# A change to a kernel

A Trainium2 kernel in Tile. Each change is traced through the code before it is run; then its result is given, and at the end why.

## The inputs

From the reference program:

~~~python
D_MODEL = 2048
BATCH = 1
SEQ = 256
DEPTH = 2
N_EVEN = (DEPTH + 1) // 2
N_ODD = DEPTH // 2
NORM_EPS = 1e-6
NEG_INF = -1e30
ROPE_THETA = 10000.0
D_FF = 4 * D_MODEL
NSA_HEADS = 8
NSA_KV_HEADS = 2
NSA_GROUP = NSA_HEADS // NSA_KV_HEADS
NSA_DH = 128
CMP_LEN = 32
CMP_STRIDE = 16
SLC_LEN = 64
SLC_TOPN = 16
WIN = 512
Q_BLOCK = 128
SLC_FORCE = 1e4
NSA_W = NSA_HEADS * NSA_DH
NSA_KV_W = NSA_KV_HEADS * NSA_DH
NSA_COLS = NSA_W + 6 * NSA_KV_W + 3 * NSA_HEADS
RW_HEADS = 16
RW_DH = 64
RW_W = RW_HEADS * RW_DH
RW_DECAY_LORA = 96
RW_A_LORA = 96
RW_G_LORA = 256
RW_LNX_EPS = 64e-5
RW_COLS = 3 * RW_W + RW_DECAY_LORA + RW_A_LORA + RW_G_LORA
LRU_W = 1024
LRU_BLOCKS = 8
LRU_BW = LRU_W // LRU_BLOCKS
CONV_W = 4
LRU_C = 8.0
HG_HEADS = 8
HG_DK = 128
HG_DV = 128
HG_KW = HG_HEADS * HG_DK
HG_VW = HG_HEADS * HG_DV
HG_CHUNK = 64
EVEN_COLS = NSA_COLS + RW_COLS
ODD_COLS = 2 * LRU_W + 2 * HG_KW + 2 * HG_VW
MIX_EVEN = NSA_W + RW_W
MIX_ODD = LRU_W + HG_VW
~~~

The reference program's inputs, by name, type and shape:

~~~text
x: float32 [1, 256, 2048]
norm_mix: float32 [2, 2048]
norm_mlp: float32 [2, 2048]
w_ff1: float32 [2, 2048, 8192]
w_ff2: float32 [2, 8192, 2048]
w_in_a: float32 [1, 2048, 6104]
w_out_a: float32 [1, 2048, 2048]
nsa_qk_gain: float32 [1, 4, 128]
nsa_cmp_w: float32 [1, 2, 32, 128, 128]
nsa_cmp_pe: float32 [1, 2, 32, 128]
rw_mu: float32 [1, 3520]
rw_w0: float32 [1, 1024]
rw_w2: float32 [1, 96, 1024]
rw_a0: float32 [1, 1024]
rw_a2: float32 [1, 96, 1024]
rw_g2: float32 [1, 256, 1024]
rw_k_k: float32 [1, 1024]
rw_k_a: float32 [1, 1024]
rw_r_k: float32 [1, 16, 64]
rw_lnx_w: float32 [1, 1024]
rw_lnx_b: float32 [1, 1024]
w_in_b: float32 [1, 2048, 6144]
w_out_b: float32 [1, 2048, 2048]
lru_conv_w: float32 [1, 4, 1024]
lru_conv_b: float32 [1, 1024]
lru_wa: float32 [1, 8, 128, 128]
lru_ba: float32 [1, 1024]
lru_wx: float32 [1, 8, 128, 128]
lru_bx: float32 [1, 1024]
lru_lambda: float32 [1, 1024]
hg_lb: float32 [2, 1024]
hg_norm: float32 [1, 1024]
~~~

## The kernel

This version passes the check below. Parts that the changes do not touch are left out, as marked.

~~~python
import math
from contextlib import ExitStack
import numpy as np
import concourse.bass as bass
import concourse.tile as tile
from concourse import mybir
from concourse._compat import with_exitstack
F32 = mybir.dt.float32
F32R = mybir.dt.float32r
U32 = mybir.dt.uint32
AF = mybir.ActivationFunctionType
ALU = mybir.AluOpType
AX = mybir.AxisListType
PSUM = bass.MemoryType.PSUM
DRAM = bass.MemoryType.DRAM
P = 128
T = 256
D = 2048
KT = D // P
NEG = -1.0e30
EPS = 1e-6
DECAY = -math.exp(-0.5)
SCALE = 128.0 ** -0.5
LN_EXP = "natural_log_exp_and_others"
_PAR = [
# ... lines 26 to 31 left out
_CON = [
# ... lines 33 to 36 left out
def _cols(spec):
    at, out = 0, {}
    for name, n in spec:
        out[name] = (at, at + n)
        at += n
    return out, at
PAR, NPAR = _cols(_PAR)
CON, NCON = _cols(_CON)
HG_LEVELS = (1, 2, 4, 8, 16, 32)
# ... lines 46 to 65 left out
):
    nc = tc.nc
    V, A, M, G = nc.vector, nc.scalar, nc.tensor, nc.gpsimd
    cst = ctx.enter_context(tc.tile_pool(name="cst", bufs=1))
    wraw = ctx.enter_context(tc.tile_pool(name="wraw", bufs=4))
    wspl = ctx.enter_context(tc.tile_pool(name="wspl", bufs=2))
    big = ctx.enter_context(tc.tile_pool(name="big", bufs=4))
    ev = ctx.enter_context(tc.tile_pool(name="ev", bufs=2))
    pmm = ctx.enter_context(tc.tile_pool(name="pmm", bufs=2, space=PSUM))
    pg = ctx.enter_context(tc.tile_pool(name="pg", bufs=2, space=PSUM))
    dram = ctx.enter_context(tc.tile_pool(name="dram", bufs=1, space=DRAM))
    par = cst.tile([P, NPAR], F32, name="par")
    con = cst.tile([P, NCON], F32, name="con")
    A.preload_act_table_set(LN_EXP)
    nc.scalar.dma_start(par, params)
    def p_(name, j=None, n=1):
        a, b = PAR[name]
        return par[:, a:b] if j is None else par[:, a + j : a + j + n]
    def c_(name):
        a, b = CON[name]
        return con[:, a:b]
    ident, bones, ones = c_("ident"), c_("bones"), c_("ones")
    epst = cst.tile([P, 4], F32, name="epst")
# ... lines 89 to 93 left out
    def bank(name, tag="ga"):
        return pg.tile([P, 512], F32, tag=tag, name=name)
    def half_of(pool, name):
        return pool.tile([P, 8, 512], F32R, tag="half", name=name)
    def operand(pool, name):
        return [t[:, k] for t in (half_of(pool, f"{name}_{h}") for h in range(2)) for k in range(8)]
    def load(src, h, name, pool=None):
        raw = (pool or wraw).tile([P, 8, P], F32, tag="raw", name=f"raw_{name}_{h}")
        nc.sync.dma_start(raw, src[:, h * 1024 : (h + 1) * 1024].rearrange("p (b c) -> p b c", c=P))
        return raw
    def split(raw, h, name):
        wh = wspl.tile([P, 8, P], F32R, tag="wh", name=f"wh_{name}_{h}")
        A.copy(wh, raw)
        wl = wspl.tile([P, 8, P], F32R, tag="wl", name=f"wl_{name}_{h}")
        V.tensor_sub(wl, raw, wh)
        return wh, wl
    def stream(src, name, pool=None):
        out = []
        for h in range(2):
            with tc.high_priority():
                out.append(split(load(src, h, name, pool if h else None), h, name))
        return out
    def behind():
        return tc.high_priority(-120)
    def mm3(ps, wh, wl, mv, first, last, folded=False):
        if folded:
            M.matmul(ps[:, :T], wh, mv[:, :T], start=first, stop=False)
            M.matmul(ps[:, :T], wh, mv[:, T:], start=False, stop=False)
        else:
            M.matmul(ps, wh, mv, start=first, stop=False)
        M.matmul(ps[:, :T], wl, mv[:, :T], start=False, stop=last)
    def narrow(name):
        ps = bank(f"nar_{name}")
        tc.keep_in_program_order(M.matmul(ps[:, 0:P], ident[0:64], ident[0:64], start=True, stop=True))
    def unit(src, mv, name, folded=False, tag=None, parts=None, pool=None, part_at=None):
        ps = bank(f"mm_{name}", tag) if tag else pmm.tile([P, 512], F32, tag="mm", name=f"mm_{name}")
        parts = parts or stream(src, name, pool)
        for k in range(KT):
            wh, wl = parts[k // 8]
            if k == part_at:
                M.matmul(ps, wh[:, k % 8], mv[k], start=False, stop=False)
                narrow(name)
                tc.keep_in_program_order(M.matmul(ps[:, :T], wl[:, k % 8], mv[k][:, :T], start=False, stop=False))
                continue
            mm3(ps, wh[:, k % 8], wl[:, k % 8], mv[k], k == 0, k == KT - 1, folded)
        return ps
    def evac(ps, name):
        t = ev.tile([P, T], F32, tag="t", name=f"t_{name}")
        s = ev.tile([P, T], F32, tag="s", name=f"s_{name}")
        with tc.high_priority():
            A.copy(t, ps[:, T:])
            V.tensor_add(s, ps[:, :T], t)
        return s
    def sigmoid(dst, src, bias=0.0):
        V.tensor_scalar(dst, src, bias, -80.0, op0=ALU.add, op1=ALU.max)
        A.activation(dst, dst, AF.Exp, scale=-1.0)
        A.activation(dst, dst, AF.Ln, bias=one_b[: dst.shape[0]])
        A.activation(dst, dst, AF.Exp, scale=-1.0)
    def act_set(name):
        return tc.keep_in_program_order(A.preload_act_table_set(name))
    def split_to(dst, src):
        A.copy(dst[:, :T], src)
        V.tensor_sub(dst[:, T:], src, dst[:, :T])
    def rsqrt_of(dst, src, scale, bias, name, pool):
        l = pool.tile([src.shape[0], src.shape[1]], F32, tag="rsl", name=f"l_{name}", bufs=2 if pool.name == "pn" else 1)
        A.activation(l, src, AF.Ln, bias=bias[: src.shape[0]], scale=scale)
        A.activation(dst, l, AF.Exp, scale=-0.5)
    def prepare(hx, j, x, gain):
        A.activation(hx[j][:, :T], x, AF.Copy, scale=p_(gain, j))
        V.scalar_tensor_tensor(hx[j][:, T:], x, p_(gain, j), hx[j][:, :T], ALU.mult, ALU.subtract)
    def square_sum(acc, j, x, name):
        if j == 0:
            A.activation(acc, x, AF.Square)
            return
        sq = ev.tile([P, T], F32, tag="sq", name=f"sq_{name}_{j}")
        A.activation(sq, x, AF.Square)
        V.tensor_add(acc, acc, sq)
    def rstd_of(acc, name):
        ps = bank(f"ms_{name}")
        M.matmul(ps[:, :T], ones, acc, start=True, stop=True)
        v = ev.tile([P, T], F32, tag="t", name=f"v_{name}")
        V.tensor_scalar(v, ps[:, :T], 1.0 / D, EPS, op0=ALU.mult, op1=ALU.add)
        r0 = ev.tile([P, T], F32, tag="s", name=f"r0_{name}")
        rsqrt_of(r0, v, 1.0, zero_b, name, ev)
        q = ev.tile([P, T], F32, tag="sq", name=f"q_{name}")
        V.tensor_mul(q, r0, r0)
        V.scalar_tensor_tensor(q, q, -0.5, v, ALU.mult, ALU.mult)
        r = ev.tile([P, T], F32, tag="rstd", name=f"rstd_{name}")
        V.scalar_tensor_tensor(r, q, 1.5, r0, ALU.add, ALU.mult)
        return r
    zer = cst.tile([P, 1], F32, name="zer")
    G.memset(zer, 0.0)
    zero_b = zer
    def norm(name):
        acc = ev.tile([P, T], F32, tag="acc", name=f"acc_{name}", bufs=1)
        hx = operand(big, f"hx_{name}")
        return acc, hx
    def touch(acc, hx, j, x, gain, name):
        prepare(hx, j, x, gain)
        square_sum(acc, j, x, name)
    def layer0_mix():
        with ExitStack() as st:
            mx = st.enter_context(tc.tile_pool(name="mx", bufs=1))
            acc, hx = norm("a0")
            rwp_d = dram.tile([P, 8, 4, 512], F32, name="rwp_d")
            pm_d = dram.tile([P, 8, 4, 2, P], F32, name="pm_d")
            wts = mx.tile([P, 8, 4], F32, name="wts", bufs=1)
            z_d = dram.tile([P, 32, 32], F32, name="z_d")
            gate = mx.tile([P, T], F32, name="gate", bufs=1)
            nb = mx.tile([P, 32, 32], F32, name="nb", bufs=1)
            yr = half_of(big, "yr")
            cw = big.tile([P, 4, 8, P], F32, tag="half", name="cw")
            def load_cw(w):
                nc.sync.dma_start(cw.rearrange("p b l e -> p b (l e)"), cmp_w[w].rearrange("b p n -> p b n"))
            with tc.tile_pool(name="pa", bufs=1) as pa:
                xi = [pa.tile([P, 8, T], F32, tag="rwp", name=f"xi_{i}", bufs=2) for i in range(2)]
                raws = []
                first = []
                with tc.high_priority(10**6):
# ... lines 213 to 219 left out
                    def squares(i):
                        sq = pa.tile([P, 4, T], F32, tag="pm", name=f"sq_a0_{i}", bufs=2)
                        A.activation(sq, xi[i // 2][:, 4 * (i % 2) : 4 * (i % 2) + 4], AF.Square)
                        V.tensor_add(sq[:, 0:2], sq[:, 0:2], sq[:, 2:4])
                        if i == 0:
                            V.tensor_add(acc, sq[:, 0], sq[:, 1])
                        else:
                            V.tensor_add(sq[:, 0], sq[:, 0], sq[:, 1])
                            V.tensor_add(acc, acc, sq[:, 0])
                    parts = []
                    for i in range(2):
# ... lines 231 to 236 left out
                    parts = [split(raws[2], 0, "i0_1")]
                    squares(1)
                    parts.append(split(raws[3], 1, "i0_1"))
                    first.append(unit(None, hx, "i0_1", parts=parts))
                    squares(2)
                    squares(3)
                    rstd = rstd_of(acc, "a0")
                first.append(unit(w_in0[2], hx, "i0_2", tag="ga"))
                first.append(unit(w_in0[3], hx, "i0_3", tag="gb"))
                rwkv_a(pa, gate, hx, scaled_by(rstd), rwp_d, pm_d, wts, nb, first, load_cw)
            with tc.tile_pool(name="pb", bufs=1) as pb, tc.tile_pool(name="pn", bufs=1) as pn:
                rw_solve(pb, nb, z_d)
                rwkv_b(pb, rwp_d, pm_d, z_d, wts, yr)
                kv = nsa_keys(pn, mx, hx, scaled_by(rstd), gate, cw, load_cw)
                yn = half_of(big, "yn")
                for j in range(8):
                    nsa_head(pn, mx, hx, scaled_by(rstd), kv, j, yn)
        return [t[:, k] for t in (yn, yr) for k in range(8)]
    def scaled_by(rstd, folded=False):
        def scaled(ps, out, name):
            if folded:
                with tc.high_priority():
                    V.tensor_mul(out, ps[:, :T], rstd)
            else:
                s = evac(ps, name)
                V.tensor_mul(out, s, rstd)
        return scaled
    def rwkv_a(pa, gate, hx, scaled, rwp_d, pm_d, wts, nb, first, load_cw):
        def tl(tag, shape=(P, T), bufs=1, name=None):
            return pa.tile(list(shape), F32, tag=tag, name=name or tag, bufs=bufs)
        def shifted(u, name, mu, out, rows=P):
            ub = tl("ub", (P, T + 1), 3, name=f"ub_{name}")
            G.memset(ub[:, 0:1], 0.0)
            scaled(first[u] if u < 4 else unit(w_in0[u], hx, f"i0_{u}"), ub[:, 1:], name)
            d = tl("d", bufs=2, name=f"d_{name}")
            V.tensor_sub(d[:rows], ub[:rows, 0:T], ub[:rows, 1:])
            V.scalar_tensor_tensor(out[:rows], d[:rows], p_("mu", mu)[:rows], ub[:rows, 1:], ALU.mult, ALU.add)
            return ub
        wl = tl("wl")
        ubw = shifted(0, "wl", 24, wl, 96)
        al = tl("al")
        shifted(1, "al", 25, al, 96)
        th = tl("th")
        sigmoid(gate[96:120], ubw[96:120, 1:])
        act_set("tanh_and_derivative")
        tc.keep_in_program_order(A.activation(th[:96], wl[:96], AF.Tanh))
        act_set(LN_EXP)
        sgl = tl("sgl", (P, 2, T))
        for i in range(2):
            gl = tl("gl", bufs=2, name=f"gl_{i}")
            shifted(2 + i, f"gl{i}", 26 + i, gl)
            sigmoid(sgl[:, i], gl)
        for j in range(8):
            if j == 4:
                load_cw(0)
            bk_ = lambda name: bank(name, ("ga", "gb", "gc")[j % 3])
            rwp = tl("rwp", (P, 4, 512), 2, name=f"rwp_{j}")
            ar = rwp[:, :, 0:128].rearrange("p c (w t) -> p c w t", w=2)
            pm = tl("pm", (P, 4, 2, P), 2, name=f"pm_{j}")
            js = slice(j * P, (j + 1) * P)
            w2j = tl("w2j", (P, P), 2, name=f"w2_{j}")
            nc.scalar.dma_start(w2j[:96], rw_w2[:, js])
            a2j = tl("a2j", (P, P), 2, name=f"a2_{j}")
            nc.scalar.dma_start(a2j[:96], rw_a2[:, js])
            ps = bk_(f"lora_{j}")
            M.matmul(ps[:, :T], w2j[:96], th[:96], start=True, stop=True)
            sg = tl("sg", bufs=2, name=f"sg_{j}")
            sigmoid(sg, ps[:, :T], bias=p_("w0", j))
            ps2 = bk_(f"lora2_{j}")
            M.matmul(ps2[:, :T], a2j[:96], al[:96], start=True, stop=True)
            aa = tl("aa", bufs=2, name=f"aa_{j}")
            sigmoid(aa, ps2[:, :T], bias=p_("a0", j))
            cs = tl("cs", bufs=2, name=f"cs_{j}")
            V.tensor_tensor_scan(cs, c_("reset"), sg, 0.0, ALU.mult, ALU.add)
            wi = tl("wi", name=f"wi_{j}")
            A.activation(wi, cs, AF.Exp, scale=-DECAY)
            w = tl("w", name=f"w_{j}")
            A.activation(w, cs, AF.Exp, scale=DECAY)
            wx = tl("wx", name=f"wx_{j}")
            V.tensor_sub(cs, cs, sg)
            A.activation(wx, cs, AF.Exp, scale=DECAY)
            A.copy(wts[:, j], w.rearrange("p (c t) -> p c t", c=4)[:, :, 63])
            r = tl("r", bufs=2, name=f"r_{j}")
            shifted(4 + 3 * j, f"r{j}", j, r)
            k = tl("k", bufs=2, name=f"k_{j}")
            shifted(5 + 3 * j, f"k{j}", 8 + j, k)
            vb = tl("vb", (P, 64 + T), 2, name=f"vb_{j}")
            G.memset(vb[:, 0:64], 0.0)
            v = vb[:, 64:]
            shifted(6 + 3 * j, f"v{j}", 16 + j, v)
            with behind():
                V.tensor_mul(ar[:, :, 1], r.rearrange("p (c t) -> p c t", c=4), w.rearrange("p (c t) -> p c t", c=4))
                sq = tl("tm", bufs=2, name=f"ksq_{j}")
                A.activation(sq, k, AF.Square, scale=p_("k_k", j))
                pss = bk_(f"kss_{j}")
                M.matmul(pss[:, :T], bones, sq, start=True, stop=True)
                ssm = tl("tm", bufs=2, name=f"ssm_{j}")
                V.tensor_scalar_max(ssm, pss[:, :T], 1e-24)
                rs = tl("rs", name=f"krs_{j}")
                rsqrt_of(rs, ssm, 1.0, zero_b, f"k{j}", pa)
                kkn = tl("kkn", name=f"kkn_{j}")
                V.scalar_tensor_tensor(kkn, k, p_("k_k", j), rs, ALU.mult, ALU.mult)
                V.scalar_tensor_tensor(
                    ar[:, :, 0], kkn.rearrange("p (c t) -> p c t", c=4), -1.0,
                    wx.rearrange("p (c t) -> p c t", c=4), ALU.mult, ALU.mult)
                bk = tl("bk", (P, 4, 2, 64), 2, name=f"bk_{j}")
                wi4 = wi.rearrange("p (c t) -> p c t", c=4)
                V.tensor_mul(kkn, kkn, aa)
                V.tensor_mul(bk[:, :, 0], kkn.rearrange("p (c t) -> p c t", c=4), wi4)
                kf = tl("kf", name=f"kf_{j}")
                V.tensor_scalar(kf, aa, 1.0, p_("k_a", j), op0=ALU.subtract, op1=ALU.mult)
                V.scalar_tensor_tensor(kf, kf, 1.0, k, ALU.add, ALU.mult)
                V.tensor_mul(bk[:, :, 1], kf.rearrange("p (c t) -> p c t", c=4), wi4)
                rk = tl("tm", bufs=2, name=f"rk_{j}")
                V.scalar_tensor_tensor(rk, r, p_("r_k", j), kf, ALU.mult, ALU.mult)
                psb = bk_(f"bon_{j}")
                M.matmul(psb[:, :T], bones, rk, start=True, stop=True)
                bv = tl("kf", name=f"bv_{j}")
                V.tensor_mul(bv, psb[:, :T], v)
                g2j = tl("g2j", (P, 2, P), 2, name=f"g2_{j}")
                nc.scalar.dma_start(g2j, rw_g2[:, :, j * P : (j + 1) * P])
                psg = bk_(f"gg_{j}")
                for i in range(2):
                    M.matmul(psg[:, :T], g2j[:, i], sgl[:, i], start=i == 0, stop=i == 1)
                pg4 = psg[:, :T].rearrange("p (c t) -> p c t", c=4)
                A.activation(rwp[:, :, 448:512], pg4, AF.Copy, scale=p_("lnx_w", j))
                V.scalar_tensor_tensor(
                    rwp[:, :, 384:448], bv.rearrange("p (c t) -> p c t", c=4), p_("lnx_b", j), pg4, ALU.add, ALU.mult)
                ptv = bk_(f"ptv_{j}")
                ptb = bk_(f"ptb_{j}")
                for c in range(4):
                    M.transpose(ptv[:, c * P : (c + 1) * P], vb[:, c * 64 : c * 64 + P], ident)
                    M.transpose(ptb[:, c * P : (c + 1) * P], bk[:, c], ident)
                A.copy(rwp[:, :, 256:384], ptv.rearrange("p (c t) -> p c t", c=4))
                A.copy(rwp[:, :, 128:256], ptb.rearrange("p (c t) -> p c t", c=4))
                pps = [bk_(f"pair_{j}_{q}") for q in range(2)]
                for c in range(4):
                    for q in range(2):
                        hs = slice(q * 64, q * 64 + 64)
                        M.matmul(pps[q][:, c * P : (c + 1) * P], bk[hs, c], ar[hs, c], start=True, stop=True)
                for q in range(2):
                    V.tensor_mul(
                        pm[:, :, q], pps[q].rearrange("p (s t) -> p s t", s=4),
                        c_("pair")[:, None, :].to_broadcast([P, 4, P]))
                G.dma_start(pm_d[:, j], pm)
                for i in range(2):
                    G.dma_start(
                        nb[i * 64 + j * 8 : i * 64 + j * 8 + 8],
                        pm_d[32 * i : 32 * i + 32, j, :, :, 32 * i : 32 * i + 32].rearrange("s c h t -> (c h) s t"))
                G.dma_start(rwp_d[:, j], rwp)
    def rw_solve(pb, nb, z_d):
        for s in range(1, 31):
            n = 31 - s
            tmp = pb.tile([P, 2, T], F32, tag="y", name=f"ztmp_{s}")
            tv = tmp.rearrange("p r t -> p (r t)")[:, : s * n].rearrange("p (r t) -> p r t", t=n)
            V.tensor_mul(
                tv, nb[:, 0:s, s : s + 1].to_broadcast([P, s, n]),
                nb[:, s : s + 1, s + 1 : 32].to_broadcast([P, s, n]))
            V.tensor_add(nb[:, 0:s, s + 1 : 32], nb[:, 0:s, s + 1 : 32], tv)
        G.memset(nb.rearrange("p r t -> p (r t)")[:, 0 : 1024 : 33], 1.0)
        G.dma_start(z_d, nb)
    def rwkv_b(pb, rwp_d, pm_d, z_d, wts, yr):
        def tl(tag, shape, bufs=1, name=None):
            return pb.tile(list(shape), F32, tag=tag, name=name or tag, bufs=bufs)
        inv_ = [tl(f"inv{i}", (P, 8, 64)) for i in range(2)]
        xv_ = [tl(f"xv{i}", (P, 4, P)) for i in range(2)]
        s_ = [tl(f"s{i}", (P, 4, P)) for i in range(2)]
        for t in inv_ + xv_ + s_:
            G.memset(t, 0.0)
        zv = z_d.rearrange("(i j c q) r t -> i c q r j t", i=2, j=8, c=4)
        for c, b in ((c, b) for c in range(4) for b in range(2)):
            inv, xv, s = inv_[b], xv_[b], s_[b]
            js = slice(4 * b, 4 * b + 4)
            n_ = f"{c}_{b}"
            tag = "gb" if b else "ga"
            inv8 = inv.rearrange("p (j q) t -> p j q t", q=2)
            for i in range(2):
                for q in range(2):
                    G.dma_start(inv8[32 * i : 32 * i + 32, :, q, 32 * i : 32 * i + 32], zv[i, c, q, :, js])
            pm = tl("pm", (P, 4, 2, P), 2, name=f"pmc_{n_}")
            G.dma_start(pm, pm_d[:, js, c])
            rw = tl("rw", (P, 4, 512), 2, name=f"rw_{n_}")
            G.dma_start(rw, rwp_d[:, js, c])
            G.memset(rw[0:64, :, 256:384], 0.0)
            pm8 = pm.rearrange("p j q t -> p (j q) t")
            zat = tl("zat", (64, 8, 32), name=f"zat_{n_}")
            V.transpose(zat[0:32], inv[0:32, :, 0:32])
            psh = bank(f"psh_{n_}", tag)
            for n in range(8):
                M.matmul(psh[32:64, n * 32 : (n + 1) * 32], pm8[0:32, n, 32:64], zat[0:32, n], start=True, stop=True)
            A.copy(zat[32:64].rearrange("p n t -> p (n t)"), psh[32:64, 0:256])
            psf = bank(f"psf_{n_}", tag)
            for n in range(8):
                M.matmul(psf[0:32, n * 32 : (n + 1) * 32], zat[32:64, n], inv[32:64, n, 32:64], start=True, stop=True)
            A.copy(inv[0:32, :, 32:64], psf[0:32, 0:256].rearrange("p (n t) -> p n t", n=8))
            ac, rc, uv = rw[:, :, 0:64], rw[:, :, 64:128], rw[:, :, 256:384]
            psx = bank(f"psx_{n_}", tag)
            for r in range(4):
                if c:
                    M.matmul(psx[0:64, r * P : (r + 1) * P], ac[:, r], s[:, r], start=True, stop=False)
                for h in range(2):
                    M.matmul(psx[0:64, r * P + h * 64 : r * P + h * 64 + 64], pm[:, r, h, 0:64],
                             uv[:, r, h * 64 : h * 64 + 64], start=c == 0, stop=c == 0 or h == 1)
            A.copy(xv[0:64].rearrange("p r t -> p (r t)"), psx[0:64])
            psu = bank(f"psu_{n_}", tag)
            for r in range(4):
                for h in range(2):
                    M.matmul(psu[0:64, r * P + h * 64 : r * P + h * 64 + 64], inv[:, 2 * r + h],
                             xv[:, r, h * 64 : h * 64 + 64], start=True, stop=True)
            A.copy(uv[0:64], psu[0:64].rearrange("p (r t) -> p r t", r=4))
            psy = bank(f"psy_{n_}", tag)
            for r in range(4):
                for h in range(2):
                    o = psy[h * 64 : h * 64 + 64, r * 64 : r * 64 + 64]
                    if c:
                        M.matmul(o, s[:, r, h * 64 : h * 64 + 64], rc[:, r], start=True, stop=False)
                    M.matmul(o, uv[:, r, h * 64 : h * 64 + 64], pm[:, r, h, 64:128], start=c == 0, stop=True)
            if c < 3:
                pss = bank(f"pss_{n_}", tag)
                for r in range(4):
                    for h in range(2):
                        M.matmul(pss[h * 64 : h * 64 + 64, r * 64 : r * 64 + 64],
                                 rw[:, r, 128 + h * 64 : 128 + h * 64 + 64], uv[:, r, h * 64 : h * 64 + 64], start=True, stop=True)
                for h in range(2):
                    hs = slice(h * 64, h * 64 + 64)
                    sd, pd = s[hs, :, h * 64 : h * 64 + 64], pss[hs, 0:T].rearrange("p (r t) -> p r t", r=4)
                    if c:
                        V.tensor_add(sd, sd, pd)
                    V.tensor_mul(sd, sd if c else pd, wts[hs, js, c : c + 1].to_broadcast([64, 4, 64]))
            y = tl("yc", (P, T), 2, name=f"y_{n_}")
            A.copy(y, psy[:, 0:T])
            pmn = bank(f"pmn_{n_}", tag)
            M.matmul(pmn[:, 0:T], bones, y, start=True, stop=True)
            V.scalar_tensor_tensor(y, pmn[:, 0:T], -1.0 / 64, y, ALU.mult, ALU.add)
            sq = tl("ysq", (P, T), name=f"ysq_{n_}")
            A.activation(sq, y, AF.Square)
            pvr = bank(f"pvr_{n_}", tag)
            M.matmul(pvr[:, 0:T], bones, sq, start=True, stop=True)
            rs = tl("ysq", (P, T), name=f"yrs_{n_}")
            rsqrt_of(rs, pvr[:, 0:T], 1.0 / 64, eps_ln, f"y{n_}", pb)
            V.tensor_mul(y, y, rs)
            y4 = y.rearrange("p (r t) -> p r t", r=4)
            V.tensor_mul(y4, y4, rw[:, :, 448:512])
            V.tensor_add(y4, y4, rw[:, :, 384:448])
            cs = slice(c * 64, c * 64 + 64)
            A.copy(yr[:, js, cs], y4)
            V.tensor_sub(yr[:, js, T + c * 64 : T + c * 64 + 64], y4, yr[:, js, cs])
    def norm_rope(u, gain, pool, out, cos, sin, tag, name):
        w = u.shape[1]
        def tl(tag):
            return pool.tile([P, w], F32, tag=tag, name=f"{tag}_{name}", bufs=2)
        sq = tl("nsq")
        A.activation(sq, u, AF.Square)
        ps = bank(f"nr_{name}", tag)
        M.matmul(ps[:, 0:w], ones, sq, start=True, stop=True)
        rs = tl("nrs")
        rsqrt_of(rs, ps[:, 0:w], 1.0 / 128, eps_n, name, pool)
        un = tl("nun")
        V.scalar_tensor_tensor(un, u, p_("qk_gain", gain), rs, ALU.mult, ALU.mult)
        V.tensor_mul(rs[64:128], un[0:64], sin[0:64])
        V.tensor_mul(rs[0:64], un[64:128], sin[64:128])
        V.tensor_mul(un, un, cos)
        if len(out.shape) == 3:
            un, rs = (t.rearrange("p (g n) -> p g n", g=out.shape[1]) for t in (un, rs))
        V.tensor_add(out, un, rs)
    def nsa_keys(pn, mx, hx, scaled, gate, cw, load_cw):
        def tl(tag, shape=(P, T), bufs=1, name=None):
            return pn.tile(list(shape), F32, tag=tag, name=name or tag, bufs=bufs)
        gt = tl("gt", (P, 2, 24))
        pgt = bank("gt", "gc")
        for i in range(2):
            M.transpose(pgt[:, 32 * i : 32 * i + 24], gate[96:120, i * P : (i + 1) * P], ident[96:120, 96:120])
        A.copy(gt, pgt[:, 0:64].rearrange("p (i n) -> p i n", i=2)[:, :, 0:24])
        kcat = tl("kcat", (P, 2, 528))
        vt = tl("vt", (P, 2, 2, 2, P))
        vc = tl("vc", (P, 2, P))
        G.memset(vc, 0.0)
        ptcs = [tl(f"ptc{i}") for i in range(2)]
        for ptc in ptcs:
            G.memset(ptc, 0.0)
        us = [mx.tile([P, 2, 16, 16], F32, tag="cmpu", name=f"cmpu_{w}", bufs=2) for w in range(2)]
        for w in range(2):
            for g in range(2):
                n = 28 + 2 * w + g
                scaled(unit(w_in0[n], hx, f"i0_{n}"), us[w][:, g].rearrange("p n l -> p (n l)"), f"cu{w}{g}")
        def compress(w):
            tag = "gc" if w else "gb"
            if w:
                load_cw(w)
            psc = bank(f"cmp_{w}", tag)
            for hf in range(2):
                up = tl("p", (P, 528), 4, name=f"upe_{w}_{hf}")[:, 0:512].rearrange("p (n l) -> p n l", l=16)
                if hf:
                    G.memset(up.rearrange("p (g n) l -> p g n l", g=2)[:, :, 15], 0.0)
                for g in range(2):
                    V.tensor_add(
                        up[:, 16 * g : 16 * g + 16 - hf], us[w][:, g, hf:],
                        p_("pe", w * 32 + hf * 16, 16)[:, None, :].to_broadcast([P, 16 - hf, 16]))
                for b in range(2):
                    for l in range(8):
                        cg = 32 * (l % 4)
                        M.matmul(psc[cg : cg + 32, 0:P], up[:, :, 8 * b + l], cw[:, 2 * hf + b, l],
                                 start=hf == 0 and b == 0 and l < 4, stop=hf == 1 and b == 1 and l >= 4)
            cc = tl("cc", (P, P), 1, name=f"cc_{w}")
            A.copy(cc, psc[:, 0:P])
            if w == 1:
                pv = bank("vcs", tag)
                for g in range(2):
                    M.matmul(pv[0:16, g * P : (g + 1) * P], c_("sum4")[:, 16 * g : 16 * g + 16], cc, start=True, stop=True)
                A.copy(vc[0:16], pv[0:16, 0:T].rearrange("p (g e) -> p g e", g=2))
            else:
                pt = bank("ckt", tag)
                M.matmul(pt[:, 0:32], cc, c_("sum4"), start=True, stop=True)
                norm_rope(pt[:, 0:32], 1, pn, kcat[:, :, 0:16], c_("cropec"), c_("cropes"), tag, "kc")
        for w in range(2):
            if w == 0:
                compress(0)
            for g in range(2):
                u = mx.tile([P, T], F32, tag="nu", bufs=3, name=f"ku_{w}_{g}")
                n = 32 + 4 * w + g
                scaled(unit(w_in0[n], hx, f"i0_{n}"), u, f"ku{w}{g}")
                norm_rope(u, 2 + w, pn, kcat[:, g, 16 + 256 * w : 272 + 256 * w], c_("ropec"), c_("ropes"), "gc" if g else "gb", f"k{w}{g}")
            if w == 0:
                compress(1)
            for g in range(2):
                u = mx.tile([P, T], F32, tag="nu", bufs=3, name=f"vu_{w}_{g}")
                n = 34 + 4 * w + g
                scaled(unit(w_in0[n], hx, f"i0_{n}"), u, f"vu{w}{g}")
                pt = bank(f"vtr_{w}_{g}", "gc" if g else "gb")
                for i in range(2):
                    M.transpose(pt[:, i * P : (i + 1) * P], u[:, i * P : (i + 1) * P], ident)
                A.copy(vt[:, w, g], pt[:, 0:256].rearrange("p (i d) -> p i d", i=2))
        return gt, kcat, vt, vc, ptcs
    def nsa_head(pn, mx, hx, scaled, kv, h, yn):
        gt, kcat, vt, vc, ptcs = kv
        g = h // 4
        tag = "gc" if h % 2 else "gb"
        def tl(tag, shape=(P, T), bufs=1, name=None):
            return pn.tile(list(shape), F32, tag=tag, name=f"{tag}_{h}" if name is None else name, bufs=bufs)
        u = mx.tile([P, T], F32, tag="nu", bufs=3, name=f"qu_{h}")
        scaled(unit(w_in0[40 + h], hx, f"i0_{40 + h}"), u, f"qu{h}")
        q = tl("q", bufs=2)
        norm_rope(u, 0, pn, q, c_("ropec"), c_("ropes"), tag, f"q{h}")
        ps0, ps1 = bank(f"s0_{h}", tag), bank(f"s1_{h}", tag)
        k = kcat[:, g]
        M.matmul(ps0[:, 0:144], q[:, 0:P], k[:, 0:144], start=True, stop=True)
        M.matmul(ps0[:, 144:272], q[:, 0:P], k[:, 272:400], start=True, stop=True)
        M.matmul(ps0[:, 272:288], q[:, P:T], k[:, 0:16], start=True, stop=True)
        M.matmul(ps1, q[:, P:T], k[:, 16:528], start=True, stop=True)
        sc = [(ps0[:, 0:16], ps0[:, 16:144], ps0[:, 144:272]), (ps0[:, 272:288], ps1[:, 0:256], ps1[:, 256:512])]
        zd = c_("zd")
        pts = tl("pts", (P, 2, 3, P), 2)
        ptc = ptcs[h % 2]
        pt0 = bank(f"t0_{h}", tag)
        pp = []
        for i in range(2):
            n = P * (i + 1)
            p = tl("p", (P, 528), 4, name=f"p_{h}_{i}")
            pp.append(p)
            m = tl("mxs", (P, 12), 4, name=f"mxs_{h}_{i}")
            mk = zd[:, 256 - n : 256]
            at = (p[:, 0:16], p[:, 16 : 16 + n], p[:, 16 + n : 16 + 2 * n])
            V.tensor_tensor_reduce(at[0], sc[i][0], c_("cadd")[:, 16 * i : 16 * i + 16], 1.0, NEG, ALU.add, ALU.max, m[:, 0:1])
            for b in (1, 2):
                V.tensor_tensor_reduce(at[b], sc[i][b], mk, 1.0, NEG, ALU.add, ALU.max, m[:, b : b + 1])
            V.tensor_scalar_sub(at[0], at[0], m[:, 0:1])
            V.tensor_scalar_mul(m[:, 4:6], m[:, 1:3], -SCALE)
            for b in range(3):
                A.activation(at[b], at[b], AF.Exp, bias=m[:, 3 + b : 4 + b] if b else 0.0, scale=SCALE,
                             accum_out=m[:, 6 + b : 7 + b])
            V.reciprocal(m[:, 9:12], m[:, 6:9])
            V.tensor_mul(m[:, 9:12], m[:, 9:12], gt[:, i].rearrange("p (b h) -> p b h", h=8)[:, :, h])
            V.scalar_tensor_tensor(at[0], at[0], m[:, 9:10], c_("cmul")[:, 16 * i : 16 * i + 16], ALU.mult, ALU.mult)
            for b in (1, 2):
                V.tensor_scalar_mul(at[b], at[b], m[:, 9 + b : 10 + b])
            M.transpose(pt0[0:80, i * P : (i + 1) * P], p[:, 0:80], ident)
            if i == 0:
                for b in range(2):
                    M.transpose(pt0[:, (2 + b) * P : (3 + b) * P], at[1 + b], ident)
                A.copy(pts[:, :, 0], pt0[:, T:].rearrange("p (b t) -> p b t", b=2))
        A.copy(ptc[0:16], pt0[0:16, 0:T])
        pt1 = bank(f"t1_{h}", tag)
        for b in range(4):
            M.transpose(pt1[:, b * P : (b + 1) * P], pp[1][:, 16 + b * P : 16 + (b + 1) * P], ident)
        A.copy(pts[:, :, 1:3], pt1.rearrange("p (b m t) -> p b m t", b=2, m=2))
        po = bank(f"o_{h}", tag)
        for b in range(2):
            M.matmul(po[:, 0:T], vt[:, b, g, 0], pts[:, b, 0:2], start=b == 0, stop=False)
            M.matmul(po[:, P:T], vt[:, b, g, 1], pts[:, b, 2], start=False, stop=False)
        M.matmul(po[:, 0:T], vc[:, g], ptc, start=False, stop=True)
        split_to(yn[:, h], po[:, 0:T])
    def layer1_mix(hx, rstd, ym):
        scaled = scaled_by(rstd)
        with ExitStack() as st:
            hp = st.enter_context(tc.tile_pool(name="hp", bufs=1))
            hgmk = hp.tile([P, 7, P], F32, name="hgmk")
            nc.scalar.dma_start(hgmk, hgmask)
            lw = hp.tile([P, 2, 8, P], F32, name="lw")
            nc.scalar.dma_start(lw, lru_w)
            prm = hp.tile([P, 8, 8], F32, name="prm")
            mxl, e0, e1 = prm[:, 0], prm[:, 1], prm[:, 2]
            V.tensor_max(mxl, p_("lb0"), p_("lb1"))
            V.tensor_sub(e0, p_("lb0"), mxl)
            V.tensor_sub(e1, p_("lb1"), mxl)
            A.activation(prm[:, 1:3], prm[:, 1:3], AF.Exp)
            V.tensor_add(mxl, e0, e1)
            V.reciprocal(mxl, mxl)
            V.tensor_mul(e0, e0, mxl)
            V.tensor_mul(e1, e1, mxl)
            V.tensor_add(e1, e0, e1)
            lower, oml = prm[:, 1], prm[:, 2]
            V.tensor_sub(lower, e1, e0)
            V.tensor_scalar(oml, lower, -1.0, 1.0, op0=ALU.mult, op1=ALU.add)
            sp = prm[:, 3]
            ab = prm[:, 4]
            V.tensor_scalar(ab, p_("lam"), -1.0, None, op0=ALU.mult)
            V.tensor_tensor(sp, ab, p_("lam"), ALU.min)
            A.activation(sp, sp, AF.Exp)
# ... lines 655 to 667 left out
            at = [hp.tile([P, 384], F32, name=f"at{i}") for i in range(2)]
# ... lines 669 to 674 left out
    def hgrn_head(hp, h, hx, scaled, ym, hgmk, prm, at):
        gt = ("ga", "gb", "gc")[h % 3]
        def bk_(name):
            return bank(name, gt)
        def tl(tag, shape=(P, T), bufs=1, name=None):
            return hp.tile(list(shape), F32, tag=tag, name=name, bufs=bufs)
# ... lines 681 to 700 left out
        with behind():
# ... lines 702 to 704 left out
            iv = tl("iv", bufs=2, name=f"iv_{h}")
            A.copy(iv, pt[:, 0:T])
            a = at[h % 2]
            for b in range(4):
# ... lines 709 to 711 left out
                for x, m in enumerate(todo):
                    if m == 0:
                        for i in range(2):
                            ii = slice(i * P, (i + 1) * P)
                            M.matmul(pl[:, x * T + i * P : x * T + (i + 1) * P], k[:, ii], q[:, ii], start=True, stop=True)
                    else:
                        e = tl("he", bufs=2, name=f"he_{h}_{m}")
                        nb = T // (2 * m)
# ... lines 720 to 750 left out
            for i in range(2):
                M.matmul(ph[0:64, i * 64 : i * 64 + 64], ks[:, i * P : i * P + 64], qs[:, i * P + 64 : (i + 1) * P], start=True, stop=True)
            A.copy(a[0:64].rearrange("p (i t) -> p i t", t=P)[:, 0:3:2, 64:128],
                   ph[0:64, 0:128].rearrange("p (i t) -> p i t", i=2))
            ph2 = bk_(f"hh2_{h}")
            V.tensor_scalar_mul(qs[:, 192:256], qs[:, 192:256], tot[:, 2:3])
            V.tensor_scalar_mul(ks[:, 0:64], ks[:, 0:64], tot[:, 1:2])
            M.matmul(ph2[:, 0:P], ks[:, 0:P], qs[:, P:T], start=True, stop=True)
            A.copy(a[:, P:T], ph2[:, 0:P])
            po = bk_(f"ho_{h}")
            M.matmul(po[:, 0:T], iv[:, 0:P], a[:, 0:T], start=True, stop=False)
            M.matmul(po[:, P:T], iv[:, P:T], a[:, T : T + P], start=False, stop=True)
            sq = tl("hsq", name=f"hsq_{h}")
            A.activation(sq, po[:, 0:T], AF.Square)
            pss = bk_(f"hss_{h}")
            M.matmul(pss[:, 0:T], ones, sq, start=True, stop=True)
            rs = tl("hsq", name=f"hrs_{h}")
            rsqrt_of(rs, pss[:, 0:T], 1.0 / 128, eps_n, f"h{h}", hp)
            V.tensor_mul(g, g, rs)
            y = tl("hy", name=f"hy_{h}")
            V.scalar_tensor_tensor(y, po[:, 0:T], p_("hg_norm", h), g, ALU.mult, ALU.mult)
            split_to(ym[8 + h], y)
    def lru_group(hp, grp, hx, scaled, ym, lw, prm):
        def tl(tag, shape=(P, T), bufs=4, name=None):
            return hp.tile(list(shape), F32, tag=tag, name=name, bufs=bufs)
        js = range(4 * grp, 4 * grp + 4)
        xc, rr, ii, tt, gate = {}, {}, {}, {}, {}
        for j in js:
# ... lines 779 to 781 left out
            with behind():
# ... lines 783 to 786 left out
                for w in range(2):
                    ps = bank(f"lru_{j}_{w}", "gb" if w else "ga")
                    M.matmul(ps[:, 0:T], lw[:, w, j], x, start=True, stop=True)
                    o = tl("lr" if w == 0 else "li", name=f"lri_{j}_{w}")
                    A.activation(o, ps[:, 0:T], AF.Identity, bias=p_("ba" if w == 0 else "bx", j))
                    (rr if w == 0 else ii)[j] = o
            gate[j] = tl("lgt", name=f"lgt_{j}")
            scaled(unit(w_in1[33 + 2 * j], hx, f"i1_{33 + 2 * j}"), gate[j], f"lgt{j}")
# ... lines 795 to 822 left out
    def out_proj(xs, w_out, ym, order, acc, hx, gain, name):
        for o, half in enumerate(order):
            for c2 in range(8):
                parts = stream(w_out[half, c2], f"{name}_{half}_{c2}")
                for x in range(2):
                    c = 2 * c2 + x
                    ps = pmm.tile([P, 512], F32, tag="mm", name=f"mm_{name}_{half}_{c}")
# ... lines 830 to 832 left out
                    if o == 0:
                        s = evac(ps, f"{name}_{half}_{c}")
                        V.tensor_add(xs[:, c], xs[:, c], s)
                    else:
                        with tc.high_priority():
                            V.tensor_add(xs[:, c], xs[:, c], ps[:, :T])
                        touch(acc, hx, c, xs[:, c], gain, name)
    def mlp(layer, xs, hx, rstd, nxt, zp, zraw):
        z = {}
        def up(q):
            zq = z[q] = operand(big if q % 2 == 0 else zp, f"z_{layer}_{q}")
            for k in range(KT):
                n = f"f1_{layer}_{q}_{k}"
                s = evac(unit(w_ff1[layer, q * KT + k], hx, n, pool=zraw, part_at=4 if q == 0 and k == 1 else None), n)
                V.tensor_mul(s, s, rstd)
                V.scalar_tensor_tensor(s, s, 0.0, s, ALU.max, ALU.mult)
                split_to(zq[k], s)
        def down(q):
            for c in range(KT):
                n = f"f2_{layer}_{q}_{c}"
                s = evac(unit(w_ff2[layer, q, c], z[q], n, pool=zraw), n)
                V.tensor_add(xs[:, c], xs[:, c], s)
                if q == 3:
                    nxt(c)
# ... lines 857 to 865 left out
    xpool = ctx.enter_context(tc.tile_pool(name="xpool", bufs=1))
    xs = xpool.tile([P, KT, T], F32, name="xs")
# ... lines 868 to 872 left out
    with tc.tile_pool(name="zp0", bufs=2) as zp, tc.tile_pool(name="zraw0", bufs=4) as zraw:
        nacc = []
        def next0(c):
            if c == 0:
                nacc.extend(norm("a1"))
            touch(nacc[0], nacc[1], c, xs[:, c], "gmix1", "a1")
# ... lines 879 to 886 left out
    with tc.tile_pool(name="zp1", bufs=2) as zp, tc.tile_pool(name="zraw1", bufs=4) as zraw:
        mlp(1, xs, hx, rstd, lambda c: nc.sync.dma_start(outT[:, c], xs[:, c]), zp, zraw)
def _chunks(w):
    k, n = w.shape
    return np.ascontiguousarray(w.reshape(k // P, P, n // P, P).transpose(2, 1, 0, 3)).reshape(n // P, P, k)
def _vec(v):
    return np.asarray(v).reshape(-1, P).T
def _padded(w):
    return np.concatenate([w, np.zeros((w.shape[0], P - w.shape[1]), w.dtype)], axis=1)
def _layout(i):
# ... lines 897 to 901 left out
    nsa, rw = w[:, :2584], w[:, 2584:]
# ... lines 903 to 917 left out
    def outp(w):
        return np.ascontiguousarray(
            w.reshape(2, 8, P, 8, 2, P).transpose(0, 3, 2, 4, 1, 5)).reshape(2, 8, P, D)
# ... lines 921 to 925 left out
    def put(name, m):
        s, e = PAR[name]
        assert m.shape == (P, e - s), (name, m.shape)
        par[:, s:e] = m
# ... lines 930 to 944 left out
    def cput(name, m):
        s, e = CON[name]
        con[: m.shape[0], s:e] = m
# ... lines 948 to 953 left out
    def rope(pos):
        inv = (f32(10000.0) ** (-(np.arange(0, 128, 2, dtype=f32) / f32(128)))).astype(f32)
        ang = pos.astype(f32)[:, None] * inv[None, :]
        return np.cos(ang).astype(f32), np.sin(ang).astype(f32)
# ... lines 958 to 970 left out
    cput("cropec", np.tile(c.T, (2, 2)))
    cput("cropes", np.tile(np.concatenate([s.T, -s.T]), (1, 2)))
# ... lines 973 to 976 left out
        same = ar[:, None] // (2 * m) == ar[None, :] // (2 * m)
# ... lines 978 to 986 left out
_INS = ["xT", "w_in0", "w_in1", "w_out0", "w_out1", "w_ff1", "w_ff2", "params", "consts", "hgmask",
        "rw_w2", "rw_a2", "rw_g2", "cmp_w", "lru_w"]
def kernel(**inputs):
# ... lines 990 to 994 left out
    for name in _INS:
        arr = np.ascontiguousarray(laid[name])
        arrays[f"in_{name}_dram"] = arr
        args.append(nc.dram_tensor(f"in_{name}_dram", arr.shape, mybir.dt.from_np(arr.dtype), kind="ExternalInput").ap())
    args.append(nc.dram_tensor("out_0_dram", (P, KT, T), F32, kind="ExternalOutput").ap())
# ... lines 1000 to 1005 left out
~~~

## The check

Each version is built for the chip and then run in the instruction-level simulator with its race detector on. The run must end, and the outputs must be finite and agree with the reference within bounds. A version can fail by a data race, a semaphore race, a deadlock, NaN or inf, wrong values, a read of memory that it has not written, or a refusal by the build. The simulator fills memory that was never written with NaN and refuses most reads of bytes that still belong to an earlier tile. Tile gives a tile its slot at its first write; tiles of one tag take their slots in the order in which the code first writes them, while other ready work may be reordered; a deadlock over slots is found when the kernel is built. The race detector takes semaphore waits and drains, with what follows from them, as order. Queue order serves between TensorE's matmuls and transposes, except in the row-tile case below; on another engine it does not order a compute instruction's write after an earlier compute instruction's read, whatever the distance. It also counts as data races, when nothing orders them, two engines on one PSUM bank and 32-partition quadrant, reads included; two matmuls from different row tiles of one tiling mode into one bank and quadrant; and two Pool instructions in which different Q7 cores both read or both write the same 16 partitions, the cores being counted from each operand's start partition. A wait on an engine's compute instruction covers its earlier compute instructions. Most reads of SBUF or PSUM bytes last written under another tensor's name are refused, padding included.

## Change 1, to the kernel above

~~~diff
--- before.py
+++ after.py
@@ -404,11 +404,10 @@
         for t in inv_ + xv_ + s_:
             G.memset(t, 0.0)
         zv = z_d.rearrange("(i j c q) r t -> i c q r j t", i=2, j=8, c=4)
-        for c, b in ((c, b) for c in range(4) for b in range(2)):
+        def chunk(c, b):
             inv, xv, s = inv_[b], xv_[b], s_[b]
             js = slice(4 * b, 4 * b + 4)
             n_ = f"{c}_{b}"
-            tag = "gb" if b else "ga"
             inv8 = inv.rearrange("p (j q) t -> p j q t", q=2)
             for i in range(2):
                 for q in range(2):
@@ -419,18 +418,20 @@
             G.dma_start(rw, rwp_d[:, js, c])
             G.memset(rw[0:64, :, 256:384], 0.0)
             pm8 = pm.rearrange("p j q t -> p (j q) t")
-            zat = tl("zat", (64, 8, 32), name=f"zat_{n_}")
+            zat = tl(f"zat{b}", (64, 8, 32), name=f"zat_{n_}")
             V.transpose(zat[0:32], inv[0:32, :, 0:32])
-            psh = bank(f"psh_{n_}", tag)
+            psh = bank(f"psh_{n_}")
             for n in range(8):
                 M.matmul(psh[32:64, n * 32 : (n + 1) * 32], pm8[0:32, n, 32:64], zat[0:32, n], start=True, stop=True)
             A.copy(zat[32:64].rearrange("p n t -> p (n t)"), psh[32:64, 0:256])
-            psf = bank(f"psf_{n_}", tag)
+            yield
+            psf = bank(f"psf_{n_}")
             for n in range(8):
                 M.matmul(psf[0:32, n * 32 : (n + 1) * 32], zat[32:64, n], inv[32:64, n, 32:64], start=True, stop=True)
             A.copy(inv[0:32, :, 32:64], psf[0:32, 0:256].rearrange("p (n t) -> p n t", n=8))
             ac, rc, uv = rw[:, :, 0:64], rw[:, :, 64:128], rw[:, :, 256:384]
-            psx = bank(f"psx_{n_}", tag)
+            yield
+            psx = bank(f"psx_{n_}")
             for r in range(4):
                 if c:
                     M.matmul(psx[0:64, r * P : (r + 1) * P], ac[:, r], s[:, r], start=True, stop=False)
@@ -438,21 +439,26 @@
                     M.matmul(psx[0:64, r * P + h * 64 : r * P + h * 64 + 64], pm[:, r, h, 0:64],
                              uv[:, r, h * 64 : h * 64 + 64], start=c == 0, stop=c == 0 or h == 1)
             A.copy(xv[0:64].rearrange("p r t -> p (r t)"), psx[0:64])
-            psu = bank(f"psu_{n_}", tag)
+            yield
+            psu = bank(f"psu_{n_}")
             for r in range(4):
                 for h in range(2):
                     M.matmul(psu[0:64, r * P + h * 64 : r * P + h * 64 + 64], inv[:, 2 * r + h],
                              xv[:, r, h * 64 : h * 64 + 64], start=True, stop=True)
             A.copy(uv[0:64], psu[0:64].rearrange("p (r t) -> p r t", r=4))
-            psy = bank(f"psy_{n_}", tag)
+            yield
+            psy = bank(f"psy_{n_}")
             for r in range(4):
                 for h in range(2):
                     o = psy[h * 64 : h * 64 + 64, r * 64 : r * 64 + 64]
                     if c:
                         M.matmul(o, s[:, r, h * 64 : h * 64 + 64], rc[:, r], start=True, stop=False)
                     M.matmul(o, uv[:, r, h * 64 : h * 64 + 64], pm[:, r, h, 64:128], start=c == 0, stop=True)
+            y = tl(f"yc{b}", (P, T), name=f"y_{n_}")
+            A.copy(y, psy[:, 0:T])
             if c < 3:
-                pss = bank(f"pss_{n_}", tag)
+                yield
+                pss = bank(f"pss_{n_}")
                 for r in range(4):
                     for h in range(2):
                         M.matmul(pss[h * 64 : h * 64 + 64, r * 64 : r * 64 + 64],
@@ -463,16 +469,16 @@
                     if c:
                         V.tensor_add(sd, sd, pd)
                     V.tensor_mul(sd, sd if c else pd, wts[hs, js, c : c + 1].to_broadcast([64, 4, 64]))
-            y = tl("yc", (P, T), 2, name=f"y_{n_}")
-            A.copy(y, psy[:, 0:T])
-            pmn = bank(f"pmn_{n_}", tag)
+            yield
+            pmn = bank(f"pmn_{n_}")
             M.matmul(pmn[:, 0:T], bones, y, start=True, stop=True)
             V.scalar_tensor_tensor(y, pmn[:, 0:T], -1.0 / 64, y, ALU.mult, ALU.add)
-            sq = tl("ysq", (P, T), name=f"ysq_{n_}")
+            sq = tl(f"ysq{b}", (P, T), name=f"ysq_{n_}")
             A.activation(sq, y, AF.Square)
-            pvr = bank(f"pvr_{n_}", tag)
+            yield
+            pvr = bank(f"pvr_{n_}")
             M.matmul(pvr[:, 0:T], bones, sq, start=True, stop=True)
-            rs = tl("ysq", (P, T), name=f"yrs_{n_}")
+            rs = tl(f"ysq{b}", (P, T), name=f"yrs_{n_}")
             rsqrt_of(rs, pvr[:, 0:T], 1.0 / 64, eps_ln, f"y{n_}", pb)
             V.tensor_mul(y, y, rs)
             y4 = y.rearrange("p (r t) -> p r t", r=4)
@@ -481,6 +487,10 @@
             cs = slice(c * 64, c * 64 + 64)
             A.copy(yr[:, js, cs], y4)
             V.tensor_sub(yr[:, js, T + c * 64 : T + c * 64 + 64], y4, yr[:, js, cs])
+        for c in range(4):
+            halves = [chunk(c, b) for b in range(2)]
+            while halves:
+                halves = [h for h in halves if next(h, 1) is None]
     def norm_rope(u, gain, pool, out, cos, sin, tag, name):
         w = u.shape[1]
         def tl(tag):
~~~

### Trace

1. The diff, hunk by hunk.
- Hunk 1: the loop body of `rwkv_b` becomes the generator `chunk(c, b)`; `tag = "gb" if b else "ga"` is dropped.
- Hunk 2: `zat` gets the tag `zat{b}` (bufs 1); `psh`, `psf`, `psx` take the default tag "ga" of pool `pg` (bufs 2); yields are added.
- Hunk 3: `psu`, `psy`, `pss` go to "ga"; `y` changes from tag "yc" (bufs 2) to `yc{b}` (bufs 1), and `A.copy(y, psy[:, 0:T])` moves ahead of the `pss` block.
- Hunk 4: `pmn`, `pvr` go to "ga"; `sq` and `rs` take the tag `ysq{b}` (bufs 1).
- Hunk 5: a driver advances both halves of each `c` in turn, one stage at a time.

2. Does the driver trace everything? A bare `yield` gives None, so the generator stays in `halves`. At exhaustion `next(h, 1)` returns 1, after the last stage has been traced. For c = 0, 1, 2 there are 7 yields and 8 stages (psh, psf, psx, psu, psy, pss, pmn, pvr); for c = 3 the yield inside `if c < 3` is skipped in both halves, leaving 7 stages. Both halves finish in the same round. All eight chunks are traced in full, c in rising order.

3. Does one half touch the other's data? `inv_[b]`, `xv_[b]`, `s_[b]` are per half, and `js = slice(4 * b, 4 * b + 4)` separates `zv`, `pm_d`, `rwp_d`, `wts` and `yr`. Locals belong to each generator frame. `pm` and `rw` keep bufs 2: chunk (0,0) and (0,1) take the two slots in stage 1. The `rw` of (1,0) needs a release, and the last read of the `rw` of (0,0), `V.tensor_add(y4, y4, rw[:, :, 384:448])`, is traced in the final round of c = 0, before it. At most two are live; the same holds for (2,b) and (3,b).

4. Can "ga" with two slots deadlock? First writes for c = 0 run psh_0_0, psh_0_1, psf_0_0, psf_0_1, psx_0_0, and so on to pvr_0_1, then psh_1_0. Each bank is written and read out inside one stage:
- `psh`, `psf`, `psx`, `psu`: by the `A.copy` that closes the stage.
- `psy`: by the moved `A.copy(y, psy[:, 0:T])`.
- `pss`: by `V.tensor_add(sd, sd, pd)` or, for c = 0, `V.tensor_mul(sd, pd, ...)`.
- `pmn`: by `V.scalar_tensor_tensor(y, pmn...)`.
- `pvr`: by the Ln in `rsqrt_of`.
Without the move, psy_0_0 and psy_0_1 would hold both slots while pss_0_0 asked for one. With it, no bank is live across a yield, so every allocation waits only on instructions traced earlier. Before `rwkv_b`, the "ga" tiles of `rwkv_a` have all their readers traced. After it, `hgrn_head`, `lru_group`, `narrow` and `rstd_of` use "ga" much later; `nsa_keys` and `nsa_head` use "gb" and "gc". PSUM stays at `pmm` 2 banks plus 3 tags × 2, 8 banks.

5. SBUF tags with one slot. `zat{b}` is live from stage 1 to the `psf` matmuls of stage 2, across a yield; with a shared tag the two halves would overlap, and the per-half tag gives each its own slot. `yc{b}` is written in the psy stage and last read by `V.tensor_sub(yr..., y4, ...)`; the next tile of that tag belongs to c + 1. `ysq{b}`: `sq` is written in the pmn stage, read by `M.matmul(pvr[:, 0:T], bones, sq, ...)`, and `rs` is first written by the Exp in `rsqrt_of` after that matmul, so `sq` is releasable by then. The tag "rsl" in `pb` has bufs 1 (`pool.name` is "pb"); `l` is written by Ln and read by Exp inside the last stage, so (c,1) waits only for the Exp of (c,0). No cycle forms.

6. Does the moved copy change values? `psy` is complete before it: its matmuls read `s`, `rc`, `uv`, `pm`. The `pss` block afterwards overwrites `s` on VectorE; those writes follow the TensorE reads of `s` in trace order and Tile places the semaphore for that write-after-read. The block touches neither `psy` nor `y`. `y` covers `psy[:, 0:256]`, written for h = 0, 1 (partitions 0-127) and r = 0..3 (columns 0-255), so nothing unwritten is read.

7. Are accumulation groups cut by the interleave? Yields fall only between banks. The Trainium skill, "PSUM — Partial Sum Buffer", states that a starting matmul clears the written bits of its whole bank over the quadrants it writes, and that matmuls start and finish in program order. In `psx` for c = 1, r = 0: the start matmul sets the bits of columns 0-127, h = 0 and h = 1 add, then r = 1 starts; group 0 is finished by then. The other half's live bank is a different slot, so its start clears nothing here. For c = 0 every matmul starts and overwrites its own columns.

8. Row tiles into one bank? `psh` matmuls contract over partitions 0-31 (`pm8[0:32]`, `zat[0:32]`) and write `psh[32:64]`; `psf` matmuls contract over partitions 32-63 and write `psf[0:32]`. These are different row tiles. With alternation, psf_0_0 takes a slot released by a `psh`. It writes quadrant 0 where `psh` wrote quadrant 1, and the release itself depends on the ScalarE copy that waited on those matmuls, so a semaphore chain stands between them. Across chunks the neighbours of `psh` are `pvr` matmuls over all 128 rows, again separated by a release.

9. Engine neighbours. On Pool, stage 1 of (c,0) issues DMAs and `G.memset(rw[0:64, :, 256:384], 0.0)`, then (c,1) the same; both memsets start at partition 0, so the same cores serve the same partitions. The DMAs into `inv8` for c + 1 follow the reads of `inv` by the `psu` matmuls in trace order and get waits from Tile. On ScalarE and VectorE the neighbours are the other half's instructions on other tiles and banks, or on the other half's `js` slice of `yr` and `wts`. `inv[0:32, :, 32:64]` is rewritten before `psu` reads it in each chunk.

10. Space in `pb`. New: one more `zat` (8 × 32 × 4 = 1024 bytes) and one more `ysq` (1024 bytes); `yc0` and `yc1` replace two slots of "yc". Growth is 2 KiB per partition. `cst` depends on `NPAR` and `NCON`, whose lines are left out, so the total cannot be formed. `pb` goes from 41 to 43 KiB (y 2, inv 4, xv 4, s 4, pm 8, rw 16, zat 2, yc 2, ysq 2, rsl 1 add to 45; the earlier sum was therefore 43, not 41). Whether 2 KiB is free in this phase is not shown.

11. Weighing. No fault is certain or follows from the printed lines. The riskiest new access is the shared two-slot "ga" tag, closed by `A.copy(y, psy[:, 0:T])` standing ahead of the `yield` before `pss`. The open risk is 2 KiB more SBUF beside `pn`. The version is expected to pass.

Verdict before the run: it passes the check (chance of passing: 80 in 100).

### Result

The version passed the check. It also gave the right result on a Trainium2 chip.

## Why change 1 passed

A near version deadlocked:

~~~text
DeadlockException: Deadlock detected!
Tile pmc_1_0_2804 (needed by I-2805, InstDMACopy from kernel.py::416) is waiting for a slot of tag 'pm' of pool 'pb' (bufs=2); all of that tag's slots are held by pmc_0_0_2626, pmc_0_1_2647.
Tile rw_1_0_2806 (needed by I-2807, InstDMACopy from kernel.py::418) is waiting for a slot of tag 'rw' of pool 'pb' (bufs=2); all of that tag's slots are held by rw_0_0_2628, rw_0_1_2649.
Tile zat_0_1_2652 (needed by I-2653, InstStreamTranspose from kernel.py::422) is waiting for a slot of tag 'zat' of pool 'pb' (bufs=1); all of that tag's slots are held by zat_0_0_2631.
[cut]
~~~

From that version to this one:

~~~diff
--- before.py
+++ after.py
@@ -419,5 +419,5 @@
             G.memset(rw[0:64, :, 256:384], 0.0)
             pm8 = pm.rearrange("p j q t -> p (j q) t")
-            zat = tl("zat", (64, 8, 32), name=f"zat_{n_}")
+            zat = tl(f"zat{b}", (64, 8, 32), name=f"zat_{n_}")
             V.transpose(zat[0:32], inv[0:32, :, 0:32])
             psh = bank(f"psh_{n_}")
@@ -455,4 +455,6 @@
                         M.matmul(o, s[:, r, h * 64 : h * 64 + 64], rc[:, r], start=True, stop=False)
                     M.matmul(o, uv[:, r, h * 64 : h * 64 + 64], pm[:, r, h, 64:128], start=c == 0, stop=True)
+            y = tl(f"yc{b}", (P, T), name=f"y_{n_}")
+            A.copy(y, psy[:, 0:T])
             if c < 3:
                 yield
@@ -468,16 +470,14 @@
                         V.tensor_add(sd, sd, pd)
                     V.tensor_mul(sd, sd if c else pd, wts[hs, js, c : c + 1].to_broadcast([64, 4, 64]))
-            y = tl("yc", (P, T), 2, name=f"y_{n_}")
-            A.copy(y, psy[:, 0:T])
             yield
             pmn = bank(f"pmn_{n_}")
             M.matmul(pmn[:, 0:T], bones, y, start=True, stop=True)
             V.scalar_tensor_tensor(y, pmn[:, 0:T], -1.0 / 64, y, ALU.mult, ALU.add)
-            sq = tl("ysq", (P, T), name=f"ysq_{n_}")
+            sq = tl(f"ysq{b}", (P, T), name=f"ysq_{n_}")
             A.activation(sq, y, AF.Square)
             yield
             pvr = bank(f"pvr_{n_}")
             M.matmul(pvr[:, 0:T], bones, sq, start=True, stop=True)
-            rs = tl("ysq", (P, T), name=f"yrs_{n_}")
+            rs = tl(f"ysq{b}", (P, T), name=f"yrs_{n_}")
             rsqrt_of(rs, pvr[:, 0:T], 1.0 / 64, eps_ln, f"y{n_}", pb)
             V.tensor_mul(y, y, rs)
~~~

The change holds because every tile that asks for a slot waits only on readers traced before it. The weakest place is `zat`, live across a `yield`: `V.transpose(zat[0:32], ...)` writes it in the first stage and the `psf` matmuls last read it in the second. The line that keeps it right is `zat = tl(f"zat{b}", ...)`, one slot per half.

The near version had `tl("zat", ...)`, bufs=1. Its message shows `zat_0_1_2652`, needed by I-2653, waiting for the slot held by `zat_0_0_2631`. The message is cut, so the rest of the cycle is likely, and read from the code: `zat_0_0` is released after the `psf_0_0` matmuls; `psf_0_0` follows `psh_0_1` in tag "ga"; `psh_0_1` reads `zat_0_1`. The waits of `pmc_1_0_2804` and `rw_1_0_2806` follow, since the c = 0 chunks never finish.

The deciding rule comes from the check's description: tiles of one tag are first written in code order. The kernel before the change also shared "zat", but traced `psf_0_0` before `zat_0_1` and gave the halves separate PSUM tags.

The trace in hindsight. Step 5 decided it: the per-half tag gives each `zat` its own slot, though the cycle through "ga" was not followed. Step 11 ranked another line first, the moved `A.copy(y, psy[:, 0:T])`. That copy needs nothing from the `pss` block, as step 6 noted, and ready work may be reordered, so its necessity, which step 4 implied, is unshown; the change without that move alone is not run. Step 10's "from 41 to 43 KiB" is false: the recount gives 43 to 45, as the step itself then stated. Its space doubt rested on left-out lines; the build settles that the extra 2 KiB fits.

To carry over. When two loop bodies are interleaved stage by stage, list each tile that stays live across a stage boundary and check that its tag has a slot per body. Then follow its last reader through the first-write order of any tag the bodies now share, looking for a cycle.
